# A change to a kernel

A Trainium2 kernel in raw Bass. Each change is traced through the code before it is run; then its result is given, and at the end why.

## The inputs

From the reference program:

~~~python
D_MODEL = 1024
BATCH = 1
SEQ = 256
DEPTH = 2
GRID_W = 64
N_EVEN = (DEPTH + 1) // 2
N_ODD = DEPTH // 2
D_FF = 4 * D_MODEL
NORM_EPS = 1e-6
SSD_HEAD_DIM = 64
SSD_WIDTH = D_MODEL
SSD_HEADS = SSD_WIDTH // SSD_HEAD_DIM
SSD_GROUPS = 2
SSD_STATE = 128
SSD_CONV = 5
SSD_CHUNK = 128
SSD_CONV_CH = SSD_WIDTH + 2 * SSD_GROUPS * SSD_STATE
NA_HEAD_DIM = 64
NA_WIDTH = D_MODEL
NA_HEADS = NA_WIDTH // NA_HEAD_DIM
NA_KH_MAX = 8
NA_KW = 16
AB_IN = SSD_WIDTH + SSD_CONV_CH + 2 * SSD_HEADS + 3 * NA_WIDTH
AB_MIX = SSD_WIDTH + NA_WIDTH
ML_HEADS = 8
ML_DV = 2 * D_MODEL // ML_HEADS
ML_DK = ML_DV // 2
ML_CHUNK = 128
ML_WIDTH = ML_HEADS * ML_DV
ML_QK = ML_HEADS * ML_DK
ML_IN = 2 * ML_QK + 2 * ML_WIDTH + 4 * ML_HEADS
_first_inputs = first_inputs
_narrow_inputs = first_inputs
DEPTH_2 = 1
N_MEM = 256
BRANCH_W = D_MODEL // 2
N_BRANCH = 3
MIX_W = N_BRANCH * BRANCH_W
FOX_HD = 64
FOX_HEADS = BRANCH_W // FOX_HD
FOX_W = FOX_HEADS * FOX_HD
Q_BLOCK = 128
S5_W = BRANCH_W
def setup_inputs(seed=0):
    out = dict(first_inputs(seed))
    for name, value in second_inputs(seed + 1).items():
        if name != "x":
            out[name + "_2"] = value
    return out
def setup_inputs(seed=0):
    import zlib
    import numpy as np
    out = dict(_drawn_inputs(seed))
    spreads = {}
    factors = {'norm_mix_2': 5.436,
     'fox_qnorm_2': 8.0,
     'fox_knorm_2': 8.0,
     's5_a_re_2': 64.0,
     's5_a_im_2': 49.024,
     's5_b_re_2': 64.0,
     's5_b_im_2': 64.0,
     's5_c_re_2': 64.0,
     's5_c_im_2': 64.0,
     's5_log_dt_2': 52.608,
     's5_b_glu_2': 64.0,
     'hg_onorm_2': 8.0,
     'norm_x_2': 8.0,
     'norm_mem_2': 8.0,
     'x_qnorm_2': 8.0,
     'x_knorm_2': 8.0,
     'norm_ffn_2': 16.251}
    for name, (base, spread) in spreads.items():
        noise = np.random.default_rng([zlib.crc32(name.encode()), seed]).standard_normal(out[name].shape)
        drawn = base * np.exp(spread * noise) if base else spread * noise
        out[name] = jnp.asarray(drawn.astype(out[name].dtype))
    for name, factor in factors.items():
        out[name] = (out[name] * factor).astype(out[name].dtype)
    return out
~~~

## The kernel

This version passes the check below. Parts that the changes do not touch are left out, as marked.

~~~python
from contextlib import ExitStack
import numpy as np
import concourse.bass as bass
from concourse import mybir
F32 = mybir.dt.float32
BF16 = mybir.dt.bfloat16
F32R = mybir.dt.float32r
I32 = mybir.dt.int32
ALU = mybir.AluOpType
ACT = mybir.ActivationFunctionType
AX = mybir.AxisListType.X
P = 128
TOK = 256
TT = TOK // P
D = 1024
KD = D // P
CK = 4
CN = 512
HI = 3
SPARE = 22912
# ... lines 21 to 30 left out
HGH = 4
# ... lines 32 to 40 left out
PRODUCTS = [
# ... lines 42 to 44 left out
    ("out0", "ab_w_out", 0, 16, groups("tok", 0, D)),
    ("up0", "mlp_w1", 0, KD, groups("feat", 0, FF1)),
    ("down0", "mlp_w2", 0, FF1 // P, groups("tok", 0, D)),
# ... lines 48 to 62 left out
    ("xo", "xo_2", 0, KD, groups("tok", 0, D)),
    ("gate_up", "w_gate_up_2", 0, KD,
     [("feat", [256 * j, 256 * j + P, FF2T * P + 256 * j, FF2T * P + 256 * j + P]) for j in range(FF2T // 2)]),
# ... lines 66 to 72 stand in the diff
    ada_groups(1, 0, 6)
def guest_groups(name):
    at = 0
    for other, places in GUESTS.items():
# ... lines 77 to 87 left out
ORDER.update({n: [(0, 0), (0, 1), (1, 0), (1, 1), (0, 2), (1, 2), (0, 3), (1, 3)] for n in ("out0", "out1")})
def stream_of(name):
# ... lines 90 to 95 left out
    after = list(zip(GUESTS.get(name, []), guest_groups(name)))
# ... lines 97 to 99 left out
    for e in range(-1, len(own)):
        out += own[e:e + 1] if e >= 0 else []
        for place, (kind, at) in after:
# ... lines 103 to 160 left out
    up, lo = np.where(f >= p, zero, full), np.where(f <= p, zero, full)
# ... lines 162 to 213 left out
def constants():
# ... lines 215 to 217 left out
    sel = (f[:, 0:64] % 32 == p % 32) & (f[:, 0:64] // 32 == p // 64)
    parts = {
        "ident": np.eye(P), "sel": sel * 1.0, "ones": np.ones((P, TOK)),
# ... lines 221 to 228 left out
    def __init__(self, sem, before):
        self.sem, self.before = sem, before
# ... lines 231 to 233 left out
    def __init__(self, eng, sem):
        self.eng, self.sem, self.n = eng, sem, 0
# ... lines 236 to 243 left out
    def __init__(self, tensor):
        self.t, self.at, self.size = tensor, 0, tensor.shape[1]
# ... lines 246 to 262 left out
    def __init__(self, f, hi, lo, made=None):
        self.f, self.hi, self.lo, self.made = f, hi, lo, made
# ... lines 265 to 269 left out
    def __init__(self, first, n, second):
        self.first, self.n, self.second = first, n, second
# ... lines 272 to 280 left out
class Core:
    def __init__(self, nc, ctx, params, consts, where_p, where_c):
# ... lines 283 to 289 left out
        self.sel = sb("sel_r", [P, 64], F32R)
# ... lines 291 to 311 left out
        self.guests = 0
        self.guest_took, self.guest_dots = self.sem("guest_took"), self.sem("guest_dots")
# ... lines 314 to 326 left out
        self.chunk_used = self.sem("chunk_used")
# ... lines 328 to 347 left out
    def __init__(self, k):
        self.k = k
# ... lines 350 to 398 left out
class MemRates(Stage):
    def __init__(self, k, rows, junk, small):
        super().__init__(k)
        self.rows, self.junk, self.small = rows, junk, small
        self.m = {n: k.mark(n, 1) for n in ("row_squares", "mem_rates")}
# ... lines 404 to 406 left out
    def scalar(self, act, st):
        act.wait_ge(self.k.mem_in, 16)
        for t in range(TT):
            ins = act.activation(self.junk[:, t, :], self.rows[:, t, :], ACT.Square, scale=1.0 / 32,
# ... lines 411 to 417 left out
    def vector(self, dve, st):
# ... lines 419 to 422 left out
        rstd(dve, st, s[:, 2:4], s[:, 4:6], s[:, 6:8], self.m["mem_rates"])
        yield
class MemTurn(Stage):
    def __init__(self, k, rows, hi, lo, norm, kept):
        super().__init__(k)
        self.rows, self.hi, self.lo, self.norm, self.kept = rows, hi, lo, norm, kept
        self.m = {n: k.mark(n, KD // 2) for n in ("turned_in", "turned_hi", "turned_lo")}
        self.stored = k.mark("mem_high_kept", 16)
# ... lines 431 to 436 stand in the diff
    def tensor(self, pe):
        k, m = self.k, self.m
        pe.wait_ge(k.mem_in, 16)
# ... lines 440 to 469 left out
    def __init__(self, k, turn, rates, kept_hi, kept, his, lo, rows):
        self.k, self.turn, self.kept_hi, self.kept, self.his, self.lo, self.rows = k, turn, kept_hi, kept, his, lo, rows
        self.rates = rates
        self.fetched, self.stored = k.mark("mem_high_in", 64), k.mark("mem_kept", 64)
# ... lines 474 to 485 left out
    def __init__(self, k, keep, rows):
        super().__init__(k)
        self.keep, self.rows = keep, rows
        self.fetched = [k.mark(f"mem_fetched{i}", 16) for i in range(2)]
# ... lines 490 to 493 left out
class FirstNorm(Stage):
    def __init__(self, k, scale, shift, xh, small):
        super().__init__(k)
        self.scale, self.shift, self.xh, self.small = scale, shift, xh, small
        self.m = {n: k.mark(n, c) for n, c in (("row_squares", 1), ("rate_in", 1), ("rows_scaled", TT),
                                               ("bank_turned", 4), ("turned_hi", KD), ("turned_lo", KD))}
# ... lines 500 to 525 left out
    def high(self, act, st, half):
        k, m = self.k, self.m
        act.wait_ge(k.guest_took, 2 * half + 2)
# ... lines 529 to 547 left out
class Inputs(Stage):
# ... lines 549 to 554 left out
    def vector(self, dve, st):
        k = self.k
        dve.wait_ge(k.inputs_in, 48)
        st(dve.tensor_copy(k.sel[:, :], k.con("sel")))
# ... lines 559 to 561 left out
    def __init__(self, k, src, nf, hi, lo, scale, ready, bank=4):
        super().__init__(k)
        self.src, self.nf, self.hi, self.lo, self.scale, self.ready, self.bank = src, nf, hi, lo, scale, ready, bank
        marks = {n: k.mark(n, nf // 2) for n in ("turned_in", "turned_hi", "turned_lo")}
        self.m = {**self.m, **marks}
# ... lines 567 to 607 left out
    def __init__(self, k, src, scale, ready, freed=(), fill=()):
        super().__init__(k, src, KD, k.h_hi, k.h_lo, scale, ready)
        self.freed, self.fill = freed, dict(fill)
# ... lines 611 to 654 left out
class LateNorm(TurnHalves):
    def __init__(self, k, gain, halves, junk, small, rate_row=None, fill=()):
        self.m = {"half_squares": k.mark("half_squares", 2)}
        if rate_row is not None:
            self.m.update({n: k.mark(n, 1) for n in ("rate_in", "rate_laid_out", "rate_row_in")})
        super().__init__(k, k.x, lambda f: gain[:, f:f + 1], lambda j: halves(j // 2), fill=fill)
        self.halves, self.junk, self.small, self.rate_row = halves, junk, small, rate_row
        self.mean = small[:, 4:6]
    def squares(self, act, half):
# ... lines 664 to 666 left out
        for t in range(TT):
            n = 2 * half + t
            ins = act.activation(self.junk[:, t, at], self.k.x[:, t, at], ACT.Square, accum_out=self.small[:, n:n + 1])
# ... lines 670 to 714 left out
class Product(Stage):
    def __init__(self, k, name, src, act_out, dve_out, act_after=None, dve_after=None, is_split=False,
                 guest=None, lead=()):
# ... lines 718 to 721 left out
        self.src, self.act_out, self.dve_out, self.guest = src, act_out, dve_out, guest
# ... lines 723 to 730 left out
        self.first_group, self.first_own = k.groups, len(k.split_chunk) + (2 if name in MEM_AT else 0)
# ... lines 732 to 769 left out
    def tensor(self, pe):
        k, src = self.k, self.src
        for stage in self.lead:
            stage.tensor(pe)
        for e, (c, i, j) in enumerate(self.own):
# ... lines 775 to 785 left out
            for kk in range(nk):
# ... lines 787 to 804 left out
                if kk == nk - 1:
                    mm.then_inc(k.chunk_used, 1)
# ... lines 807 to 814 left out
    def mem_part(self, pe, mem, j, kks):
        k, (c, s) = self.k, self.mem_chunks[j]
        bank = 2 * (self.mem_group % 2)
        hi, lo = mem.his[MEM_AT[self.name]], mem.lo
# ... lines 819 to 826 left out
        for kk in kks:
# ... lines 828 to 833 left out
            if kk == CK - 1:
                mm.then_inc(k.chunk_used, 1)
    def mem_on_act(self, act, mem):
        k = self.k
        act.wait_ge(k.chunk_used, self.mem_chunks[1][1] + 1)
        act.wait_ge(*mem.rates.m["mem_rates"].at(1))
        act.activation(mem.rows[:, 0, :], k.ps[:, 2 * (self.mem_group % 2), :], ACT.Identity,
                       scale=mem.rates.small[:, 4:5]).then_inc(k.act_took, 1)
    def mem_on_dve(self, dve, mem):
        k = self.k
        dve.wait_ge(k.chunk_used, self.mem_chunks[1][1] + 1)
        dve.wait_ge(*mem.rates.m["mem_rates"].at(1))
# ... lines 846 to 850 left out
    def narrow(self, pe, e, c):
        k, src, s = self.k, self.src, self.first_own + e
        pe.wait_ge(k.hi_done, s + 1)
        pe.wait_ge(k.lo_done, s + 1)
        for f in range(KD):
# ... lines 856 to 860 left out
            if f == KD - 1:
                mm.then_inc(k.chunk_used, 1)
# ... lines 863 to 897 left out
    def take_on_act(self, act, st, e):
# ... lines 899 to 901 left out
        act.wait_ge(self.k.chunk_used, self.first_own + e + 1)
# ... lines 903 to 913 left out
    def take_guests(self, dve, st, e):
        k = self.k
        for n, _ in self.guests_after.get(e, []):
            dve.wait_ge(k.guest_dots, 4 * n + 4)
            self.guest.take(dve, st, n).then_inc(k.guest_took, 1)
# ... lines 919 to 947 left out
    def take_on_dve(self, dve, st, e):
# ... lines 949 to 951 left out
        dve.wait_ge(self.k.chunk_used, self.first_own + e + 1)
# ... lines 953 to 958 left out
class FirstProduct(Product):
# ... lines 960 to 982 left out
    def take_opening(self, dve, st, n):
        dve.wait_ge(self.k.guest_dots, 4 * n + 4)
        self.guest.take(dve, st, n).then_inc(self.k.guest_took, 1)
# ... lines 986 to 1008 left out
def split_hi(k, act, upto):
    while k.split["act"] < min(upto, len(k.split_chunk)):
# ... lines 1011 to 1014 left out
        if s >= HI:
            act.wait_ge(k.chunk_used, s - HI + 1)
# ... lines 1017 to 1028 left out
    def __init__(self, k, *stages):
        super().__init__(k)
        self.stages, self.name = stages, stages[0].name
# ... lines 1032 to 1044 left out
    def __init__(self, k, main, *guests):
        super().__init__(k)
        self.main, self.guests = main, guests
# ... lines 1048 to 1067 left out
    def __init__(self, steps):
        self.steps, self.n = steps, 0
# ... lines 1070 to 1074 left out
def paced(parts, to_the_end=False):
    def due(q):
        if q is None:
            return None if to_the_end else parts[-1][1]
        n = parts[0][0]
        for n0, n1, q0, q1 in parts:
            if q > q0:
                n = n0 + -(-(n1 - n0) * min(q - q0, q1 - q0) // (q1 - q0))
        return n
    return due
class Threaded:
    def __init__(self, stage):
        self.stage, self.parts = stage, {}
    def on(self, who, program, *args):
        if who not in self.parts:
            self.parts[who] = Progress(program(*args))
        return self.parts[who]
class GainRow(Stage):
    def __init__(self, k, gain, row, bank, freed=()):
        super().__init__(k)
        self.gain, self.row, self.bank, self.freed = gain, row, bank, freed
        self.m = {n: k.mark(n, c) for n, c in (("gain_laid_out", 1), ("gain_row_in", 2))}
# ... lines 1097 to 1119 left out
class PostProduct(Product):
    def __init__(self, k, name, src, y, junk, small, guest=None):
        super().__init__(k, name, src, True, True, guest=guest)
        self.before_mem = None
        self.y, self.junk, self.small = y, junk, small
        self.m = {n: k.mark(n, 2) for n in ("post_squares", "post_rows")}
# ... lines 1126 to 1140 left out
    def squares_on_act(self, act, e):
# ... lines 1142 to 1144 left out
        act.wait_ge(k.chunk_used, self.first_own + e + 1)
        if i == 1:
            act.wait_ge(*self.m["post_squares"].at(1))
            act.wait_ge(k.act_took, k.act_groups[self.first_group + 1])
# ... lines 1149 to 1153 left out
    def rows_on_dve(self, dve, e):
# ... lines 1155 to 1158 left out
        dve.wait_ge(k.chunk_used, self.first_own + e + 1)
# ... lines 1160 to 1165 left out
class Join(Stage):
    def __init__(self, k, post, scale, shift, rate_row, bank, mem, next_ready=None):
        super().__init__(k)
        self.mem, self.next_ready = mem, next_ready
        self.post, self.scale, self.shift, self.rate_row, self.bank = post, scale, shift, rate_row, bank
        self.m = {n: k.mark(n, c) for n, c in (("post_rate_in", 2), ("x_joined", 4), ("half_squares", 2),
                                               ("rate_in", 2), ("rate_laid_out", 1), ("rate_row_in", 1),
                                               ("bank_turned", 4), ("rows_scaled", KD), ("turned_hi", KD),
                                               ("turned_lo", KD))}
# ... lines 1175 to 1203 left out
    def scalar(self, act, st):
        k, m, s, junk = self.k, self.m, self.post.small, self.post.junk
        self.post.squares_on_act(act, len(self.post.own) - 1)
        split_hi(k, act, self.product.first_own + 1)
        act.wait_ge(k.act_took, k.act_groups[self.post.first_group + 2])
# ... lines 1209 to 1266 left out
    def __init__(self, k, uo, n):
        super().__init__(k)
        self.uo, self.n = uo, n
        self.m = {name: k.mark(name, n) for name in ("hidden_hi", "hidden_lo")}
    def follow(self, up):
        self.first = up.first_group
# ... lines 1273 to 1315 left out
    def __init__(self, k, mods):
        self.k, self.mods = k, mods
# ... lines 1318 to 1348 left out
    def __init__(self, k, src, nf, dst, scale=None):
        super().__init__(k)
        self.src, self.nf, self.dst, self.scale = src, nf, dst, scale
        self.turned = k.mark("bank_turned", nf // 2)
# ... lines 1353 to 1383 left out
    def __init__(self, k, heads, w, q, keys, v, out, buf, table=None, lead=None):
# ... lines 1385 to 1390 left out
        self.small = buf.take(3, TT, 16)
# ... lines 1392 to 1481 left out
    def __init__(self, k, xp):
        super().__init__(k)
        self.xp = xp
# ... lines 1485 to 1495 left out
def in0_stage(k, xp, xc, zs, qT, kT, v, z_in, guest, norm, mem_stored):
    first = k.groups
# ... lines 1498 to 1513 left out
    def act_after(act, st, i):
        if i in (7, 8):
            at = 4 * (i - 7) + 2
            act.wait_ge(k.dve_took, k.dve_groups[first + i + 1])
            act.activation(zs[:, at:at + 2, :], zs[:, at:at + 2, :], ACT.Silu).then_inc(z_in.sem, 1)
# ... lines 1519 to 1532 left out
    def __init__(self, k, ssd):
        super().__init__(k)
        self.ssd = ssd
# ... lines 1536 to 1603 left out
class Ssd(Stage):
    def __init__(self, k, xp, xc, xt, cb, cs4, bias, tmp, e, in0):
        super().__init__(k)
        self.xp, self.xc, self.xt, self.cb, self.cs4, self.bias = xp, xc, xt, cb, cs4, bias
        self.tmp, self.e, self.first, self.narrow_in = tmp, e, in0.first_group, in0.narrow_in()
        self.m = {n: k.mark(n, c) for n, c in (
            ("biased", 1), ("log_in", 1), ("rates_in", 1), ("steps_in", 1), ("log_steps_in", 1), ("sums_in", 2),
            ("sums_hi", 1), ("sums_lo", 1), ("offsets_in", 1), ("offsets_turned", 1), ("offsets_taken", 1),
            ("first_tap", 3), ("convolved", 3), ("silu_in", 3), ("cb_in", 2), ("cb_taken", 2), ("x_turned", 4), ("x_taken", 4),
            ("decay_args", 2 * NH), ("decays_in", 2 * NH), ("weights_in", NH), ("head_out", NH), ("head_taken", NH // 2))}
    def tensor(self, pe):
# ... lines 1615 to 1639 left out
        def args(h, d):
# ... lines 1641 to 1645 left out
            pe.matmul(bank, k.sel[:, 32 * d + h:32 * d + h + 1].broadcast_to([P, P]),
# ... lines 1647 to 1759 left out
            yield
        take(NH // 2 - 1)
        yield
class SsdNorm(Stage):
    def __init__(self, k, xc, zs, zs_r, xc_r, rows, in0, z_in):
        super().__init__(k)
        self.first, self.guests, self.z_in = in0.first_group, k.guests, z_in
        self.xc, self.zs, self.zs_r, self.xc_r, self.rows = xc, zs, zs_r, xc_r, rows
        self.m = {n: k.mark(n, c) for n, c in (
            ("gated", 2), ("squared", 2), ("squares_summed", 1), ("squares_taken", 1), ("ssd_scaled", KD), ("mixed_hi", KD), ("mixed_lo", KD))}
    def made(self, f):
        return [self.m["mixed_hi"].at(f + 1), self.m["mixed_lo"].at(f + 1)]
    def tensor(self, pe):
        k, m = self.k, self.m
        yield
        pe.wait_ge(k.guest_took, self.guests)
        for f in range(KD):
            if f % 4 == 0:
                pe.wait_ge(*m["squared"].at(f // 4 + 1))
            mm = pe.matmul(k.ps[:, ADA, 0:TOK], k.con("ones")[:, 0:P], self.zs[:, f, :], start=f == 0, stop=f == KD - 1)
        mm.then_inc(m["squares_summed"].sem, 1)
        yield
# ... lines 1782 to 1797 left out
    def vector(self, dve, st):
        k, m = self.k, self.m
        dve.wait_ge(*self.z_in.at(2))
# ... lines 1801 to 1827 left out
    def __init__(self, k, table, bias, turn, rates):
        super().__init__(k)
        self.table, self.dram, self.turn, self.rates = table, bias, turn, rates
        self.loaded = [k.mark(f"na_table{i}", 32) for i in range(2)]
# ... lines 1832 to 1842 left out
class Neighbours(Stage):
    def __init__(self, k, q, keys, v, table, bias, sb, pt, small, hi, lo, ssd, norm, tables):
        super().__init__(k)
        self.q, self.keys, self.v, self.table, self.dram = q, keys, v, table, bias
        self.sb, self.pt, self.small, self.hi, self.lo, self.ssd, self.norm = sb, pt, small, hi, lo, ssd, norm
        self.m = {n: k.mark(n, NH) for n in ("scores_in", "maxima_in", "probs_in", "shares_in", "probs_turned",
                                             "probs_taken", "heads_out")}
        self.m.update({n: k.mark(n, NH // 2) for n in ("heads_hi", "heads_lo")})
        self.loaded = tables.loaded
# ... lines 1852 to 1966 left out
class GatePrep(Stage):
    def follow(self, in1):
        self.narrow_in = in1.narrow_in()
    def __init__(self, k, tmp, negm, acol, floor):
        super().__init__(k)
        self.tmp, self.negm, self.acol, self.floor = tmp, negm, acol, floor
        self.m = {n: k.mark(n, c) for n, c in (("biased", 1), ("log_in", 1), ("sums_in", 1), ("sums_turned", 1),
                                               ("gates_split", 2), ("gates_in", 2),
                                               ("negated", 1), ("gates_hi", 1))}
# ... lines 1976 to 2003 left out
    def vector(self, dve, st):
# ... lines 2005 to 2032 left out
        for at in (0, 32):
            dve.tensor_tensor(parts(self.negm[64 + at:96 + at, :]), twice(tmp[at:at + 32, 1, :]),
                              parts(self.negm[at:at + 32, :]).bitcast(F32), ALU.subtract) \
               .then_inc(m["gates_split"].sem, 1)
        yield
class Mlstm(Stage):
    def __init__(self, k, qT, kT, v, o, sel, gate, h, e, sc, small, junk, hi, lo, first, guests, o_in):
        super().__init__(k)
        self.qT, self.kT, self.v, self.o, self.sel, self.gate = qT, kT, v, o, sel, gate
        self.h, self.e, self.sc, self.small, self.junk = h, e, sc, small, junk
        self.hi, self.lo, self.first, self.guests, self.o_in = hi, lo, first, guests, o_in
        self.steps = [("cell", i) for i in range(5)] + [("norm", 0), ("cell", 5), ("turn", 0), ("cell", 6), ("turn", 1),
                      ("cell", 7), ("cell", 8), ("norm", 1), ("cell", 9), ("turn", 2), ("cell", 10), ("turn", 3)]
        self.steps += [("cell", i) for i in range(11, 2 * MH + 1)]
        self.steps += [("norm", 2), ("turn", 4), ("turn", 5), ("norm", 3), ("turn", 6), ("turn", 7)]
        self.m = {n: k.mark(n, c) for n, c in (
# ... lines 2049 to 2061 left out
    def tensor(self, pe):
        k, m = self.k, self.m
        def cell(i, turns):
            h, d = i // 2, i % 2
            if d == 0:
# ... lines 2067 to 2071 left out
                for s in range(2):
                    mm = pe.matmul(k.ps[:, 5, s * TOK:(s + 1) * TOK], self.kT[:, h, s * P:(s + 1) * P],
                                   self.qT[:, h, :], start=True, stop=True)
# ... lines 2075 to 2077 left out
            else:
                pe.wait_ge(*self.gate.m["gates_split"].at(2))
            c = 32 * d + h
            bank = k.ps[:, 4, 0:3 * P]
            pe.matmul(bank, self.sel[:, c:c + 1].broadcast_to([P, P]), self.gate.negm[:, P * (1 - d):P * (4 - d)],
                      start=True, stop=False)
            pe.matmul(bank, k.mask_bf[:, 10 * P:11 * P], k.mask_bf[:, 3 * P * d:3 * P * (d + 1)],
                      start=False, stop=True).then_inc(m["ml_args"].sem, 1)
        def out(i):
            h, d = i // 2, i % 2
            if i == 0:
                pe.wait_ge(k.guest_took, self.guests)
                pe.wait_ge(*self.gate.m["gates_in"].at(2))
            if i % 4 == 0:
                self.took(pe, (2, 3, 8, 9)[i // 4])
            pe.wait_ge(*m["ml_weights"].at(i + 1))
            if i >= 1:
                pe.wait_ge(*m["ml_heads"].at(2 * i))
# ... lines 2096 to 2117 left out
        for kind, i in self.steps:
            if kind == "cell":
                if i < 2 * MH:
                    cell(i, turns)
# ... lines 2122 to 2128 left out
    def scalar(self, act, st):
        k, m = self.k, self.m
        act.wait_ge(*self.after.kept_at(1))
        for kind, i in self.steps:
            if kind == "cell" and i < 2 * MH:
                h, d = i // 2, i % 2
                act.wait_ge(*m["ml_args"].at(i + 1))
                if i == 0:
                    act.wait_ge(*self.gate.m["gates_in"].at(2))
# ... lines 2138 to 2141 left out
                act.activation(e[:, 0:cut], ps[:, 0:cut], ACT.Exp, bias=self.gate.acol[:, 0, c:c + 1])
                act.activation(e[:, cut:3 * P], ps[:, cut:3 * P], ACT.Exp, bias=self.gate.acol[:, 1, c:c + 1]) \
                   .then_inc(m["ml_decays"].sem, 1)
            elif kind == "norm":
                act.wait_ge(*m["ml_heads"].at(8 * i + 8))
                for n in range(4):
                    t, h = n // 2, 2 * i + n % 2
                    ins = act.activation(self.junk[:, n, :], self.h[:, t, h * MDV:(h + 1) * MDV], ACT.Square,
# ... lines 2150 to 2157 left out
    def vector(self, dve, st):
        k, m, sm = self.k, self.m, self.small
        def weigh(i):
            h, d = i // 2, i % 2
            sc = self.sc[:, h % 2, :]
            if d == 0:
                dve.wait_ge(*m["ml_products"].at(h + 1))
                dve.tensor_copy(sc, k.ps[:, 5, :]).then_inc(m["ml_copied"].sem, 1)
# ... lines 2166 to 2168 left out
            if d == 0:
                st(dve.tensor_tensor(e[:, 0:TOK], e[:, 0:TOK], sc[:, 0:TOK], ALU.mult))
                ins = dve.tensor_tensor(e[:, TOK:3 * P], e[:, TOK:3 * P], sc[:, 3 * P:4 * P], ALU.mult)
            else:
                st(dve.tensor_tensor(e[:, 0:P], e[:, 0:P], sc[:, 0:P], ALU.mult))
                ins = dve.tensor_tensor(e[:, P:3 * P], e[:, P:3 * P], sc[:, TOK:4 * P], ALU.mult)
            ins.then_inc(m["ml_weights"].sem, 1)
        def take(i):
            h, d = i // 2, i % 2
            c = 32 * d + h
            a, b = sm[:, 0, 2 * (i % 2):2 * (i % 2) + 2], sm[:, 1, 2 * (i % 2):2 * (i % 2) + 2]
# ... lines 2180 to 2185 left out
            st(dve.tensor_tensor(a, a, self.gate.floor[:, :, c], ALU.max))
# ... lines 2187 to 2197 left out
        dve.wait_ge(*self.after.kept_at(1))
        for kind, i in self.steps:
            if kind == "cell":
# ... lines 2201 to 2204 left out
            elif kind == "norm":
                at = slice(4 * i, 4 * i + 4)
                dve.wait_ge(*m["head_squares"].at(i + 1))
                st(dve.tensor_scalar(sm[:, 3, at], sm[:, 2, at], 1.0 / MDV, EPS, ALU.mult, ALU.add))
                rstd(dve, st, sm[:, 3, at], sm[:, 4, at], sm[:, 5, at])
                self.took(dve, (4, 5, 10, 11)[i])
                dve.wait_ge(*self.o_in.at(i + 1))
                for n in range(4):
                    t, h = n // 2, 2 * i + n % 2
                    dst = self.h[:, t, h * MDV:(h + 1) * MDV]
                    dve.scalar_tensor_tensor(dst, dst, sm[:, 4, 4 * i + n:4 * i + n + 1],
# ... lines 2216 to 2224 left out
def layer1_stages(k, mods, base, small, guest, post, mem, more, next_ready):
# ... lines 2226 to 2228 left out
    qT, kT = ar.take(8, TOK), ar.take(8, TOK)
# ... lines 2230 to 2239 left out
    sm = ar.take(6, 16)
    sc = ar.take(2, 4 * P)
    gain_row = ar.take(1, D)[:, 0, :]
    assert ar.at <= SPARE
    negm, sel = k.arena_lo[:, at_negm:at_negm + 4 * P], k.arena_lo[:, at_negm + 4 * P:at_negm + 4 * P + 64]
    hi = [k.arena_lo[:, at_q + n * 8 * TOK:at_q + (n + 1) * 8 * TOK].rearrange("p (f c) -> p f c", c=TOK)
          for n in range(2)]
    lo = k.arena_lo[:, at_v:at_v + TT * MH * (MDV + 2)].rearrange("p (t a c) -> p t a c", t=TT, a=MH // 2)
    lo = lo[:, :, :, 0:2 * TOK].rearrange("p t a (f c) -> p t a f c", c=TOK)
    junk = tmp[:, 0:4, :]
    y, junk2 = region(k, at_o).take(TT, D), region(k, at_o + TT * D).take(2, CN)
    class Columns(Stage):
        def vector(self, dve, st):
# ... lines 2253 to 2255 left out
            st(dve.tensor_tensor(sel, ident[:, 0:64], ident[:, 64:P], ALU.add))
# ... lines 2257 to 2260 left out
    first = k.groups + 1
    o_in = k.mark("output_gates_in", 4)
    def act_out(act, st, i, bank):
        kind, n = order[i]
        if kind == "q":
            return act.activation(qT[:, 4 * n:4 * n + 2, :], pairs(bank), ACT.Identity, scale=MDK ** -0.5)
        if kind == "k":
            return act.activation(kT[:, 4 * n:4 * n + 2, :], pairs(bank), ACT.Identity)
# ... lines 2269 to 2271 left out
    def dve_out(dve, st, i, bank):
        kind, n = order[i]
        if kind == "q":
            return dve.tensor_scalar(qT[:, 4 * n + 2:4 * n + 4, :], pairs(bank), MDK ** -0.5, None, ALU.mult)
        if kind == "k":
            return dve.tensor_copy(kT[:, 4 * n + 2:4 * n + 4, :], pairs(bank))
# ... lines 2278 to 2280 left out
    def act_after(act, st, i):
        kind, n = order[i]
        if kind == "o":
            act.wait_ge(k.dve_took, k.dve_groups[first + i + 1])
            act.activation(o[:, 1, n * CN:(n + 1) * CN], o[:, 1, n * CN:(n + 1) * CN], ACT.Sigmoid) \
               .then_inc(o_in.sem, 1)
    join = Join(k, post, mods[1][:, 1, :], mods[1][:, 0, :], region(k, post.at_row).take(1, TOK)[:, 0, :],
                spare_pair(k), mem)
    gate = GatePrep(k, tmp, negm, acol, floor)
    in1 = Product(k, "in1", Operand(None, k.h_hi, k.h_lo, join.made), act_out, dve_out, act_after, None, guest=guest,
                  lead=(join, Columns(k)))
    in1.end_fill = 4
    join.follow(in1)
    gate.follow(in1)
    cell = Mlstm(k, qT, kT, v, o, sel, gate, h, e, sc, sm, junk, hi, lo, first, k.guests, o_in)
    cell.after = mem
    out1 = PostProduct(k, "out1", cell, y, junk2, small, guest)
    out1.at_row = at_o
    out1.before_mem = mem, 2, [cell.m["mixed_hi"].at(2 * MH), cell.m["mixed_lo"].at(2 * MH)]
    gain = GainRow(k, mods[1][:, 2, :], gain_row, 4, out1.before_mem[2])
    out1.follow(gain)
    tail = Threaded(cell)
    stages = [
        Woven(k, in1, (Threaded(gate), paced([(0, 5, 8, 23)])),
              (tail, paced([(0, 11, 36, 68), (11, 13, 68, 74), (13, 18, 76, 86), (18, 23, 86, 100)]))),
        Woven(k, out1, (tail, paced([(23, 29, 0, 12)], True)), (Threaded(gain), paced([(0, 2, 14, 18)]))),
    ]
    mlp_stage, down1 = mlp(k, 1, mods[1], base, small, guest, out1, mem, more, next_ready)
    return stages + [mlp_stage], down1
class HeadScale(Stage):
    def __init__(self, k, y, heads, w, factor, sq, small, extra=None):
        super().__init__(k)
        self.y, self.heads, self.w, self.factor, self.extra = y, heads, w, factor, extra
        self.sq, self.small = sq, small
# ... lines 2315 to 2325 left out
        for lo, hi, f in self.factor:
# ... lines 2327 to 2337 left out
    def __init__(self, k, tmp, negc, in2):
        super().__init__(k)
        self.tmp, self.negc, self.narrow_in = tmp, negc, in2.narrow_in()
        self.m = {n: k.mark(n, 1) for n in ("forget_biased", "forget_log_in", "forget_summed")}
# ... lines 2342 to 2365 left out
class S5Prep(Stage):
    def __init__(self, k, v, bb, spread, bT, mag, turns):
        super().__init__(k)
        self.v, self.bb, self.spread, self.bT, self.mag, self.turns = v, bb, spread, bT, mag, turns
        self.m = {"phase": k.mark("s5_phase", 2), "exp": k.mark("s5_exp", 2), "sin": k.mark("s5_sin", 2),
                  "spread": k.mark("s5_spread", 4), "turned": k.mark("s5_turned", 2), "taken": k.mark("s5_taken", 2)}
    def scalar(self, act, st):
        k, m, v = self.k, self.m, self.v
        act.wait_ge(*self.after.kept_at(2))
# ... lines 2375 to 2474 left out
class S5(Stage):
    def __init__(self, k, uT, bT, mag, turns, cs, n, r, cos, sn, ab, g, h, b2, z, first, gate):
# ... lines 2477 to 2479 left out
        self.first, self.gate = first, gate
# ... lines 2481 to 2484 left out
    def tensor(self, pe):
        k, m = self.k, self.m
        yield
        def drive(i):
            if i == 0:
                pe.wait_ge(k.act_took, k.act_groups[self.first + 1])
                pe.wait_ge(k.dve_took, k.dve_groups[self.first + 1])
                pe.wait_ge(*self.gate.m["forget_biased"].at(1))
# ... lines 2493 to 2524 left out
    def scalar(self, act, st):
        k, m = self.k, self.m
        def tables(i):
# ... lines 2528 to 2539 left out
        tables(0)
# ... lines 2541 to 2564 left out
    def vector(self, dve, st):
# ... lines 2566 to 2568 left out
        dve.wait_ge(*self.after.kept_at(3))
# ... lines 2570 to 2626 left out
    def __init__(self, k, f, key, b, tmp, first):
        super().__init__(k)
        self.f, self.key, self.b, self.tmp, self.first = f, key, b, tmp, first
        self.m = {n: k.mark(n, c) for n, c in (("hg_log_in", 1), ("hg_summed", 2 * HGH), ("hg_key_in", 1))}
# ... lines 2631 to 2664 left out
        self.first, self.s5 = in2, s5
# ... lines 2666 to 2804 left out
    def __init__(self, k, qk, sq, small, qkT, in2, hgrn):
        super().__init__(k)
        self.qk, self.sq, self.small, self.qkT, self.first, self.hgrn = qk, sq, small, qkT, in2, hgrn
        self.m = {n: k.mark(n, c) for n, c in (("qk_squares", TT), ("fox_rates", 1), ("qk_scaled", TT),
                                               ("fox_turned", 4), ("fox_qk", 4))}
# ... lines 2810 to 2866 left out
class Fox(Stage):
    def __init__(self, k, qkT, negc, v, sb, pt, small, hi, lo, in2, prep, gate, hg_norm):
        super().__init__(k)
        self.qkT, self.negc, self.v, self.sb, self.pt, self.small = qkT, negc, v, sb, pt, small
        self.hi, self.lo, self.first, self.prep, self.gate, self.hg_norm = hi, lo, in2, prep, gate, hg_norm
        self.m = {n: k.mark(n, FOXH) for n in ("scores_in", "maxima_in", "probs_in", "shares_in", "probs_turned",
                                               "probs_taken", "heads_out")}
        self.m.update({n: k.mark(n, FOXH // 2) for n in ("heads_hi", "heads_lo")})
    def made(self, f):
        return [self.m["heads_hi"].at(f + 1), self.m["heads_lo"].at(f + 1)]
    def tensor(self, pe):
# ... lines 2878 to 2920 left out
        pe.wait_ge(*self.gate.m["forget_summed"].at(1))
# ... lines 2922 to 2980 left out
    first = k.groups + 1
# ... lines 2982 to 3002 left out
    def __init__(self, k, gl, first):
        super().__init__(k)
        self.gl, self.first, self.opened = gl, first, k.mark("gates_opened", 3)
# ... lines 3006 to 3022 left out
    def __init__(self, k, name, src, take, lead=()):
        super().__init__(k, name, src, None, None, lead=lead)
        self.take = take
# ... lines 3026 to 3045 left out
    def __init__(self, k, uo, side, rate_row, norm):
        super().__init__(k)
        self.uo, self.side, self.rate_row, self.norm = uo, side, rate_row, norm
        self.n = FF2T // 2
        self.m = {n: k.mark(n, self.n) for n in ("swi_silu", "gated_product", "hidden_hi", "hidden_lo")}
# ... lines 3051 to 3090 left out
    def __init__(self, k, o, gate, junk, small, hi, lo, hgrn):
        super().__init__(k)
        self.o, self.gate, self.junk, self.small, self.hi, self.lo = o, gate, junk, small, hi, lo
        self.hgrn = hgrn
        self.m = {n: k.mark(n, c) for n, c in (("head_squares", 1), ("head_gated", 1), ("heads_turned", 2),
                                               ("mixed_hi", 2), ("mixed_lo", 2))}
# ... lines 3097 to 3150 left out
    def __init__(self, k, z, zo, s5):
        super().__init__(k)
        self.z, self.zo, self.s5 = z, zo, s5
        self.m = {n: k.mark(n, 1) for n in ("glu_hi", "glu_lo")}
# ... lines 3155 to 3166 left out
class GluTail(Stage):
    def __init__(self, k, gate, z, z_hi, z_lo, hi, lo, glu_in):
        super().__init__(k)
        self.gate, self.z, self.z_hi, self.z_lo, self.hi, self.lo, self.glu_in = gate, z, z_hi, z_lo, hi, lo, glu_in
        self.m = {n: k.mark(n, 1) for n in ("glu_whole", "gated_product", "glu_hi", "glu_lo")}
# ... lines 3172 to 3176 left out
    def scalar(self, act, st):
# ... lines 3178 to 3180 left out
        act.activation(self.hi, self.gate, ACT.Identity).then_inc(self.m["glu_hi"].sem, 1)
        yield
        yield
    def vector(self, dve, st):
# ... lines 3185 to 3189 left out
        dve.tensor_tensor(self.gate, self.gate, self.z, ALU.mult).then_inc(m["gated_product"].sem, 1)
# ... lines 3191 to 3193 left out
        dve.tensor_tensor(self.lo, self.gate, self.hi.bitcast(F32), ALU.subtract).then_inc(m["glu_lo"].sem, 1)
        yield
class KeyNorm(Stage):
    def __init__(self, k, rows, junk, small, kT, fetch, hg_norm):
        super().__init__(k)
        self.rows, self.junk, self.small, self.kT, self.fetch, self.hg_norm = rows, junk, small, kT, fetch, hg_norm
        self.m = {n: k.mark(n, c) for n, c in (("qk_squares", 1), ("qk_scaled", 1), ("bank_turned", 4), ("key_in", 4))}
# ... lines 3201 to 3267 left out
    def __init__(self, k, qT, sqT, kT, v, sb, pt, small, hi, lo, key_norm, eps):
        super().__init__(k)
        self.eps = eps
        self.qT, self.sqT, self.kT, self.v, self.sb, self.pt = qT, sqT, kT, v, sb, pt
        self.small, self.hi, self.lo, self.key_norm = small, hi, lo, key_norm
        self.m = {n: k.mark(n, c) for n, c in (("xa_sums", 2), ("xa_rates", 2), ("scores_in", 4), ("maxima_in", 4),
                                               ("probs_in", 4), ("shares_in", 4), ("probs_turned", 4), ("probs_taken", 4),
                                               ("heads_out", 4), ("heads_hi", 4), ("heads_lo", 4))}
    def follow(self, queries, fetch):
        self.first, self.fetch = queries.first_group, fetch
# ... lines 3278 to 3435 left out
def block2_stages(k, base, small, keep, s5, post):
# ... lines 3437 to 3443 left out
    hi, hg = ar.take(TT, 512), ar.take(TT, 512)
# ... lines 3445 to 3471 left out
    sm, sm4 = k.fox_small[:, 0:96].rearrange("p (a t h) -> p a t h", a=3, t=TT), \
        k.fox_small[:, 96:224].rearrange("p (a t h) -> p a t h", a=4, t=TT)
    view = lambda at, lo: (k.arena_lo if lo else k.arena.t)[:, at:at + 4 * TOK].rearrange("p (a b) -> p a b", b=TOK)
    first = k.groups + 1
# ... lines 3476 to 3478 left out
    gate = ForgetGate(k, tmp, negc, in2)
    s5_stage = S5(k, suT, bT, mag, turns, cs, n, r, cos, sn, ab, g, h, b2, z, first, gate)
    s5_stage.after = keep
# ... lines 3482 to 3485 left out
    junk = region(k, work + 4 * TOK * 4).take(TT * HGH, P)
# ... lines 3487 to 3491 left out
    hg_norm = HgNorm(k, ho, hg, junk, small[:, 16:48].rearrange("p (a b) -> p a b", a=4), view(at_su + 8 * TOK, True),
                     view(at_hi, True), hgrn)
    fox = Fox(k, qkT, negc, fv, sb, pt, sm, view(at_fqk, True), view(at_fqk + 4 * TOK, True), first, prep, gate, hg_norm)
# ... lines 3495 to 3519 left out
    kT = region(k, at_k).take(KD, TOK)
    key_norm = KeyNorm(k, xk, junk4, small[:, 48:80].rearrange("p (a b) -> p a b", a=4), kT, fetch, hg_norm)
# ... lines 3522 to 3526 left out
    merged = TurnHalves(k, gl[:, :, 0:D], None,
                        lambda j: [(k.dve_took, k.dve_groups[fox_out.first_group + j // 2 + 1])],
                        [key_norm.m["key_in"].at(4)])
    mix_out = DveProduct(k, "mix_out", Operand(None, k.h_hi, k.h_lo, merged.made), add_to_x(k))
    halves = lambda product: lambda half: [(k.dve_took, k.dve_groups[product.first_group + half + 1])]
# ... lines 3532 to 3535 left out
    qT, sqT, xa_sb, xa_pt = xa_buf.take(KD, TOK), xa_buf.take(KD, TOK), xa_buf.take(2, TT, TOK), xa_buf.take(2, 2, TOK)
    cross = CrossAttention(k, qT, sqT, kT, xv, xa_sb, xa_pt,
# ... lines 3538 to 3549 left out
    swi.first = gate_up.first_group
    swi_down = DveProduct(k, "swi_down", Operand(None, uo.hi, uo.lo, swi.made), add_to_x(k))
    k.result_groups = swi_down.first_group
    q0 = CK * len(in2.own)
    later = lambda parts: [(n0, n1, q0 + a, q0 + b) for n0, n1, a, b in parts]
    return [
        Woven(k, Chain(k, in2, glu, hg_out, s5_out, fox_out, mix_out, queries, xo, gate_up, swi_down),
              (Threaded(gate), paced([(0, 3, 8, 14)])), (Threaded(s5_stage), paced([(0, 21, 12, 70)])),
              (Threaded(hg_prep), paced([(0, 1, 56, 57), (1, 3, 57, 66)])),
              (Threaded(hgrn), paced([(0, 21, 70, 94)])),
              (Threaded(hg_norm), paced([(0, 1, 97, 98), (1, 2, 103, 104), (2, 3, 107, 108), (3, 4, 108, 109)])),
              (Threaded(prep), paced([(0, 3, 94, 101), (3, 4, 101, 102), (4, 6, 109, 111)])),
              (Threaded(glu_split), paced([(0, 1, 109, 110)])),
              (Threaded(gates), paced([(0, 2, 102, 104), (2, 3, q0 + 4, q0 + 5)])),
              (Threaded(fox), paced([(0, 12, 111, q0 + 19)])),
              (Threaded(glu_tail), paced(later([(0, 4, 5, 12)]))),
              (Threaded(key_norm), paced(later([(0, 1, -4, -3), (1, 2, 10, 11), (2, 3, 12, 13), (3, 4, 21, 22),
                                                (4, 5, 22, 23)]))),
              (Threaded(merged), paced(later([(0, 2, 25, 27), (2, 4, 31, 33)]))),
              (Threaded(norm_x), paced(later([(0, 2, 41, 43), (2, 4, 44, 46), (4, 5, 46, 48)]))),
              (Threaded(cross), paced(later([(0, 4, 56, 60), (4, 8, 60, 68)]))),
              (Threaded(norm_ffn), paced(later([(0, 2, 73, 75), (2, 4, 77, 79), (4, 5, 81, 82)]))),
              (Threaded(swi), paced(later([(0, 1, 89, 90), (1, 11, 93, 173), (11, 12, 167, 171)]), True))),
    ]
def all_stages(k, bias, kept, kept_hi):
    ar = k.arena
    small, mods = ar.take(1, 96)[:, 0, :], [ar.take(6, KD) for _ in range(2)]
# ... lines 3577 to 3587 left out
    qT, kT, v = ar.take(KD, TOK), ar.take(KD, TOK), ar.take(TT, D)
# ... lines 3589 to 3612 left out
    y, junk = region(k, at_c).take(TT, D), region(k, at_c + TT * D).take(2, CN)
    gain_row = region(k, at_c + 3 * D).take(1, D)[:, 0, :]
    z_in = k.mark("z_gate_in", 2)
    first_norm = FirstNorm(k, mods[0][:, 1, :], mods[0][:, 0, :], region(k, at_t).take(TT, D), small[:, 8:16])
    mem_rows = region(k, at_t).take(TT, D)
    mem_lo = ring2(SPARE, KD, TOK, True)
    mem_turn = MemTurn(k, mem_rows, ring2(at_z, KD, TOK, True), mem_lo, first_norm, kept_hi)
    mem_rates = MemRates(k, mem_rows, region(k, SPARE).take(TT, D), k.fox_small[:, 0:8])
    at_m = base + 2 * 32 * TOK + 2 * TT * D
# ... lines 3622 to 3627 stand in the diff
    na = Neighbours(k, lambda h, t: qT[64 * (h % 2):64 * (h % 2) + 64, h // 2, t * P:(t + 1) * P],
# ... lines 3629 to 3647 stand in the diff
    mlp_stage, down0 = mlp(k, 0, mods[0], base, small, Conditions(k, mods), out0, mem)
    stages.append(mlp_stage)
    at_s5 = ARENA - 1024
    s5 = ar.t[:, at_s5:].rearrange("p (c n) -> p c n", c=2), mods[0][:, 0:2, :].rearrange("p a b -> p (a b)"), \
        mods[0][:, 2:4, :].rearrange("p a b -> p (a b)")
# ... lines 3653 to 3658 left out
    prep.after = mem
    layer1, down1 = layer1_stages(k, mods, base, small, Conditions(k, mods), down0, mem,
                                  [(Threaded(prep), paced([(0, 10, 72, 120)], True))],
# ... lines 3662 to 3665 left out
def mlp(k, layer, mod, base, small, guest, post, mem, more=(), next_ready=lambda: []):
# ... lines 3667 to 3669 left out
    y, junk, gain_row = ar.take(TT, D), ar.take(2, CN), ar.take(1, D)[:, 0, :]
# ... lines 3671 to 3673 left out
    if layer == 0:
        gain = GainRow(k, mod[:, 5, :], gain_row, 4, [(k.guest_took, len(FIRST_PARTS) + 8)])
        join = Join(k, post, mod[:, 4, :], mod[:, 3, :], row, spare, mem, next_ready)
    else:
        gain = GainRow(k, mod[:, 5, :], gain_row, 6, [(k.guest_took, len(GUEST_GROUPS))])
        join = Join(k, post, mod[:, 4, :], mod[:, 3, :], row, spare, mem, next_ready)
    threads = [(Threaded(gain), paced([(0, 2, 68, 72)]))]
# ... lines 3681 to 3683 left out
    down = PostProduct(k, f"down{layer}", Operand(None, uo.hi, uo.lo, hidden.made), y, junk, small, guest)
    down.at_row = base + 2 * 32 * TOK
    down.follow(gain)
    return Woven(k, Chain(k, up, down), (Threaded(hidden), paced([(0, 8, 9, 73)])), *threads, *more), down
def program(nc, x, stream, params, consts, mem, masks, bias, cond, out, where_p, where_c):
    with ExitStack() as ctx:
        k = Core(nc, ctx, params.shape[1], consts.shape[1], where_p, where_c)
        kept = nc.dram_tensor("kept", (2, P, TT, D), F32).ap()
        kept_hi = nc.dram_tensor("kept_hi", (P, KD, TOK), F32).ap()
# ... lines 3693 to 3702 left out
        def _(sp):
# ... lines 3704 to 3711 left out
                load(c, c)
                if c == 1:
                    sp.dma_start(k.x[:, :, :], x[0].rearrange("(t p) d -> p t d", p=P)).then_inc(k.x_in, 16)
# ... lines 3715 to 3721 stand in the diff
            for half in range(2):
                at = slice(half * CN, (half + 1) * CN)
                sp.wait_ge(k.dve_took, k.dve_groups[k.result_groups + half + 1])
# ... lines 3725 to 3768 left out
~~~

## The check

Each version is built for the chip and then run in the instruction-level simulator with its race detector on. The run must end, and the outputs must be finite and agree with the reference within bounds. A version can fail by a data race, a semaphore race, a deadlock, NaN or inf, wrong values, a read of memory that it has not written, or a refusal by the build. The simulator fills memory that was never written with NaN and refuses most reads of bytes that still belong to an earlier tile.

## Change 1, to the kernel above

~~~diff
--- before.py
+++ after.py
@@ -66,7 +66,8 @@
     ("swi_down", "w_down_2", 0, FF2T, groups("tok", 0, D)),
 ]
 MEM_AT = {"up0": 0, "in1": 1, "up1": 2, "in2": 3}
-GUESTS = {"in0": [-1, -1, 0, 0, 2, 5, 8, 11, 14, 17], "up0": [1, 3, 5, 7, 9, 11], "down0": [1, 4, 7, 10, 13],
+GUESTS = {"in0": [-1, -1, 0, 0, 12, 16, 20], "out0": [4, 6, 7],
+          "up0": [1, 3, 5, 7, 9, 11], "down0": [1, 4, 7, 10, 13],
           "out1": [3], "up1": [3, 9]}
 FIRST_PARTS = [(0, 0), (1, 0), (0, 1), (1, 1)]
 GUEST_GROUPS = [ada_groups(0, part, part + 1)[half] for part, half in FIRST_PARTS] + ada_groups(0, 2, 6) + \
@@ -431,6 +432,7 @@
     def gpsimd(self, pool, st):
         k = self.k
         pool.wait_ge(*self.norm.m["bank_turned"].at(4))
+        pool.wait_ge(k.chunk_used, self.after)
         pool.dma_start(self.rows, k.mem_dram).then_inc(k.mem_in, 16)
         pool.wait_ge(*self.m["turned_hi"].at(KD // 2))
         pool.dma_start(self.kept, self.hi).then_inc(self.stored.sem, 16)
@@ -3622,6 +3624,7 @@
     mem_his = [ring2(at, KD, TOK, True) for at in (at_m, at_m, base + 8 * D, at_m)]
     mem = MemGroups(k, mem_turn, mem_rates, kept_hi, kept, mem_his, mem_lo, region(k, at_m).take(TT, CN))
     tables = BiasLoad(k, table, bias, mem_turn, mem_rates)
+    mem_turn.after = 4
     in0 = in0_stage(k, xp, xc, zs, qT, kT, v, z_in, Conditions(k, mods), first_norm, mem_turn.stored)
     ssd = Ssd(k, xp, xc, xt, cb, cs4, biases, tmp, e, in0)
     norm = SsdNorm(k, xc[:, 0:KD, :], zs, ring2(at_z, KD, TOK, True), ring2(at_x, KD, TOK, True), rows, in0, z_in)
@@ -3629,19 +3632,19 @@
                     lambda h: kT[64 * (h % 2):64 * (h % 2) + 64, h // 2, :],
                     lambda h, s: v[:, s, h * HP:(h + 1) * HP], table, bias, na_sb, na_pt, na_small, na_hi, na_lo, ssd, norm, tables)
     src = Joined(Operand(None, norm.zs_r, norm.xc_r, norm.made), KD, Operand(None, na_hi, na_lo, na.made))
-    out0 = PostProduct(k, "out0", src, y, junk, small)
+    out0 = PostProduct(k, "out0", src, y, junk, small, Conditions(k, mods))
     out0.at_row = at_c
     out0.before_mem = mem, 0, [na.m["heads_lo"].at(NH // 2), na.m["probs_taken"].at(NH)]
     gain = GainRow(k, mods[0][:, 2, :], gain_row, 4, [na.m["maxima_in"].at(NH)])
     out0.follow(gain)
-    steps_due = paced([(0, 7, 8, 36)])
+    steps_due = paced([(0, 7, 11, 36)])
     ssd_due = paced([(0, 7, 15, 22), (7, 13, 22, 29), (13, 19, 29, 36), (19, 21, 38, 40), (21, 54, 40, 76)])
     norm_due, na_in, na_out = paced([(0, 4, 76, 84)]), paced([(0, 6, 81, 92)]), paced([(6, 19, 0, 24)], True)
     tail = Threaded(na)
     stages += [
-        Woven(k, in0, (Threaded(Inputs(k)), paced([(0, 1, 6, 7)])),
-              (Threaded(mem_rates), paced([(0, 2, 6, 10)])), (Threaded(mem_turn), paced([(0, 4, 6, 14)])),
-              (Threaded(tables), paced([(0, 1, 16, 17)])),
+        Woven(k, in0, (Threaded(Inputs(k)), paced([(0, 1, 10, 11)])),
+              (Threaded(mem_rates), paced([(0, 2, 17, 19)])), (Threaded(mem_turn), paced([(0, 4, 17, 25)])),
+              (Threaded(tables), paced([(0, 1, 28, 29)])),
               (Threaded(SsdSteps(k, ssd)), steps_due), (Threaded(ssd), ssd_due), (Threaded(norm), norm_due), (tail, na_in)),
         Woven(k, out0, (tail, na_out), (Threaded(gain), paced([(0, 2, 24, 27)]))),
     ]
@@ -3715,7 +3718,7 @@
             for c in range(RING, k.chunks):
                 sp.wait_ge(*k.release[c - RING])
                 load(c, c % RING)
-                if c == 10:
+                if c == 13:
                     sp.dma_start(k.par_all[:, first:], params[:, first:]).then_inc(k.inputs_in, 16)
                     sp.dma_start(k.con_all[:, early:], consts[:, early:]).then_inc(k.inputs_in, 16)
                     sp.dma_start(k.mask_bits[:, :], masks).then_inc(k.inputs_in, 16)
~~~

### Trace

1. The diff, in order.
 - `GUESTS`: in0 goes from ten entries, last one 17, to seven, last one 20; out0 gains `[4, 6, 7]`. This touches the conditioning dots, bank `ADA`, `guest_dots`, `guest_took`, and the columns of `mods[0]`.
 - `MemTurn.gpsimd`: a new wait on `chunk_used` at `self.after` before the load of `self.rows`.
 - `mem_turn.after = 4`.
 - `out0` receives a `Conditions` guest.
 - Pacing in the in0 weave: `Inputs` 6..7 becomes 10..11, `mem_rates` 17..19, `mem_turn` 17..25, `tables` 28..29, steps 11..36. `ssd_due`, `norm_due` and `na_in` stay.
 - The SP load of parameters, constants and masks moves from c == 10 to c == 13.

2. Guest numbering. The old list gives in0 guests 0 to 9. The new one gives in0 guests 0 to 6 and out0 guests 7, 8, 9, so up0 still begins at 10. `GUEST_GROUPS` begins with four first parts (parts 0 and 1), then `ada_groups(0, 2, 6)`. Part 2 is therefore guests 4 and 5, part 3 is 6 and 7, part 4 is 8 and 9, part 5 is 10 and 11. The constant `len(FIRST_PARTS) + 8` = 12 in `mlp` still means that part 5 is complete. That numbering closes.

3. Part 2 for out0's gain row: guests 4 and 5 sit after own chunks 12 and 16 of in0. `GainRow` in out0 runs at q 24..27 of the next weave, after both. No fault appears.

4. The new pool wait. Is `chunk_used` >= 4 reachable before anything blocks on `mem_in`? `paced` with (0, 4, 17, 25) yields 0 for q <= 17 and ceil(4*1/8) = 1 at q = 18. Each own chunk takes CK = 4 ticks, as `q0 = CK * len(in2.own)` shows. At q = 18 the PE is inside own chunk 4, with chunks 0..3 issued and `mm.then_inc(k.chunk_used, 1)` done four times. The wait in `MemTurn.tensor`, `pe.wait_ge(k.mem_in, 16)`, therefore follows the increments that the pool needs. `MemRates.scalar` starts at q = 18 as well. This closes as far as the printed lines go.

5. The later load. `dve.wait_ge(k.inputs_in, 48)` moves to q = 11 and SP issues the loads once chunk 13 is admitted by `release[13 - RING]`. RING and the release entries are left out, so no finding rests on this.

6. in0's pacing axis. `AB_IN` = 1024 + 1536 + 32 + 3072 = 5664 columns: eleven 512-wide groups plus a 32-column narrow one. K is 8 tiles, so each full group is two chunks of CK = 4, giving 22 chunks, plus the narrow one: 23. 4*23 = 92, which is exactly the end of `na_in = paced([(0, 6, 81, 92)])`. So q counts four ticks per own chunk and guests add none.

7. Who waits for in0's guests within in0? `SsdNorm.__init__` has `self.guests = k.guests`, and `norm` is built after `in0_stage`. With in0 now holding seven guests, the value is 7 (it was 10). `SsdNorm.tensor` reads
 `yield`
 `pe.wait_ge(k.guest_took, self.guests)`
 and then writes bank `ADA` with the ones matmuls. The wait protects the bank from the guests' dots. It sits on the PE queue.

8. When is this wait placed on the PE queue? `norm_due` = (0, 4, 76, 84), unchanged. At q = 77, ceil(4*1/8) = 1: the first step ends at the bare `yield`. At q = 78, ceil(8/8) = 1. At q = 79, ceil(12/8) = 2: the second step runs, containing the wait. 79 lies in own chunk 19 (ticks 76..80).

9. When are the guests' dots issued on the same queue? The stream and the product place a guest after own chunk e. Under the old list the last one is e = 17, finished by q = 72, ahead of 79. Under the new list guest 6 is at e = 20, whose own matmuls end at q = 84. The dots of guest 6 are therefore later in PE program order than the wait at q = 79.

10. Can `guest_took` reach 7 by another route? For guest 6 its increment is `self.guest.take(dve, st, n).then_inc(k.guest_took, 1)` in `take_guests`, preceded by `dve.wait_ge(k.guest_dots, 4 * n + 4)`. For n = 6 this wants 28 dots. Guests 0..5 (e = -1, -1, 0, 0, 12, 16) give 24 and a `guest_took` of 6. The remaining four come from PE instructions behind the PE's own wait for 7. PE waits for DVE and DVE for PE: a cycle. The Trainium skill's "Debugging Trainium Hangs" lists an unsatisfiable set of semaphore waits as a usual cause of a hang.

11. Does the conclusion depend on a tick or a step off by one? If the wait belonged to step 3 it would be due at q = 81 (ceil(20/8) = 3), and for step 4 at q = 83 (ceil(28/8) = 4). All lie before q = 84. If the narrow product consumed no ticks and came before chunk 20, chunk 20 would end at q = 80, still after 79. The body of `Woven` and the exact accounting of `k.guests` are left out; the old schedule (72 before 79) and the 92-tick end agree with this reading.

12. out0's guests. Number 9 follows e = 7, the last own chunk. `Join.scalar` handles the last chunk through `squares_on_act(act, len(self.post.own) - 1)`. Whether the DVE calls `take_guests` for that chunk, and whether `Join` waits for part 4, stands in lines left out. It would matter only later.

13. Memory overlap. `mem_turn` (q 18..24) now coincides with `ssd` steps 1..7 (q 16..22) rather than preceding them. Their banks and `at_t` neighbours are left out, so a race there can be neither shown nor excluded.

14. Weighing. The certain fault is the PE's wait for `guest_took` >= 7 ahead of its own dots for guest 6. It holds on every schedule, because both are on one queue in program order. Possible troubles around `mem_turn` come earlier but rest on unseen lines. The forecast is a deadlock within in0, near own chunk 19.

Verdict before the run: it deadlocks (chance of passing: 7 in 100).

### Result

The version deadlocked.

~~~text
DeadlockException: Deadlock detected!
simulate(): machine quiescent with 10 timeline(s) still parked — deadlock:
  Core 0: DVE waits for PE, PE waits for DVE.
  Core 0: DVE is stuck at I-12851 (TensorScalarPtr, kernel.py:1812): squares_summed (Sem163) is 0 and must be >= 1. PE I-1824 (Matmult, kernel.py:1781) would add 1, but comes 8 instructions after I-1815, where PE is stuck.
  Core 0: PE is stuck at I-1815 (EventSemaphore, just before kernel.py:1781): guest_took (Sem104) is 6 and must be >= 7. DVE I-12944 (TensorTensor, kernel.py:1332) would add 1, but comes 65 instructions after I-12851, where DVE is stuck; 17 more instructions would add to it.
  Core 0: ACT is stuck at I-10825 (Activation, kernel.py:1923): maxima_in (Sem169) is 0 and must be >= 1. DVE I-12879 (TensorScalarPtr, kernel.py:1962) would add 1, but comes 17 instructions after I-12851, where DVE is stuck; 27 more instructions would add to it.
  Core 0: PL is stuck at I-15741 (EventSemaphore, just before kernel.py:479): stage_done (Sem117) is 0 and must be >= 3. ACT I-10889 (Drain, just before kernel.py:1912) would add 1, but comes 39 instructions after I-10825, where ACT is stuck; 20 more instructions would add to it.
  Core 0: SP is stuck at I-135 (DMACopy, kernel.py:3711): chunk_used (Sem114) is 19 and must be >= 20. PE I-1830 (Matmult, kern
~~~

## Trying a fix

Steps 7 to 10 found PE's wait, and the message shows the cycle: PE stops at I-1815 with guest_took at 6 of 7, while DVE at I-12851 waits for squares_summed. A repair can put guest 6 before the norm's wait; place 17, the old last place, does so and keeps seven guests.

~~~diff
--- before.py
+++ after.py
@@ -67,5 +67,5 @@
 ]
 MEM_AT = {"up0": 0, "in1": 1, "up1": 2, "in2": 3}
-GUESTS = {"in0": [-1, -1, 0, 0, 12, 16, 20], "out0": [4, 6, 7],
+GUESTS = {"in0": [-1, -1, 0, 0, 12, 16, 17], "out0": [4, 6, 7],
           "up0": [1, 3, 5, 7, 9, 11], "down0": [1, 4, 7, 10, 13],
           "out1": [3], "up1": [3, 9]}
~~~

With guest 6 after own chunk 17, its four dots and its take precede the norm's steps on PE and DVE, so guest_took reaches 7. The count of guests is unchanged. The hidden risk lies in out0: bank ADA may still serve the neighbours, guest 9 follows the last chunk, and Join reads parts 3 and 4 soon afterwards. Those left-out lines keep the odds moderate. Chance of passing: 50 in 100.

The patched version failed with a data race.

~~~text
RaceCondition: Single-core race (core 0)
WRITE(ring_at_49) without proper synchronization with prior op WRITE(ring_at_49) which is DVE instruction #210, but this WRITE is only synchronized with DVE instructions through #207. The current op is SDMA packets on HWDGE queue of SP (qSPDynamicHW) engines 0,1,2,3,4,5,6,7,8,9,10,11,12,13,14,15 (#42 on engine 0).
Prior Instruction I-12803 : DVE TENSOR_TENSOR_REDUCE out=[dt.float32@ring_at_49_set+1024:[[14336, 128], [1, 1024]], dt.float32@arena_at_53_set+119:[[25984, 128], [1, 1]]] in=[dt.float32@ring_at_49_set+1024:[[14336, 128], [1, 1024]], dt.float32@arena_at_53_set+24960:[[25984, 128], [1, 1024]], 0, 1] isa_opcode=174 verify=True op_name=TENSOR_TENSOR_REDUCE rd1_en=True subdim=0 shape=CustomDveShape.TTSS imm2=0.0 row=1 perf_max=0 stateful=False 
[cut]
~~~

### A second try, on top of the first

The first fault is gone, and its patch exposed another: place 17 stands directly behind 16. Instruction I-12803 writes arena column 119, which is 96 + 2 * 8 + 7, the last column of part 2, so it is the last dot of guest 5. SP reloads that ring slot while synchronized only through DVE instruction #207, not #210. Likely the slot's release counts guest_dots, which the next guest's early dots can fill. The message is cut before naming that wait. A repair can keep neighbouring guests apart: places 8, 11, 14, 17 passed originally. The same slip stands in out0 at 6, 7; two guests at 4, 6 keep the spacing of up0 and leave its last chunk free. Guest 7 moves back to in0.

~~~diff
--- before.py
+++ after.py
@@ -67,5 +67,5 @@
 ]
 MEM_AT = {"up0": 0, "in1": 1, "up1": 2, "in2": 3}
-GUESTS = {"in0": [-1, -1, 0, 0, 12, 16, 17], "out0": [4, 6, 7],
+GUESTS = {"in0": [-1, -1, 0, 0, 8, 11, 14, 17], "out0": [4, 6],
           "up0": [1, 3, 5, 7, 9, 11], "down0": [1, 4, 7, 10, 13],
           "out1": [3], "up1": [3, 9]}
~~~

The total stays at ten before up0, and all eight guests of in0 are issued before the norm's wait, which becomes 8. Spacing of three in in0 and two in out0 matches places that passed elsewhere. The risk is that the race has another source, such as a wait tied to group parity, or that out0's guests collide with the neighbours' bank or with the use of part 4 in Join. Both rest on left-out lines. Chance of passing: 48 in 100.

The patched version passed the check.

The patched version's pass confirms that eight guests meet the norm's wait, not why the race went; it was not run on a chip. The patch cures the deadlock, but takes out0 from three guests to two and restores places 8, 11, 14, 17. "The first fault is gone" was not yet shown: I-12803 precedes I-12851. The `guest_dots` reading guessed at left-out lines, and so did the spacing rule drawn from it; no run tested out0's places alone. The first try set the dots of guest 6 before the norm on PE and DVE, but the race message shows such dots on DVE.

## Why change 1 failed

The deciding rule comes from the code and the message: a queue that runs in order cannot be made to wait, directly or through another queue, for work placed behind its own wait. The take of guest 6 stands on DVE behind the norm's step that needs the sums PE is holding back, which alone closes the cycle. Before the change the last in0 guest followed chunk 17, ahead of the norm, so the wait for 10 could be met. A chip would hang too, since the Trainium skill names unsatisfiable waits as a cause of hangs.

The race has its own rule: a ring slot may be reloaded only after a wait that covers the last instruction using it. Where a wait asks for at least a count of increments that each add 1, as here, an increment it did not mean to count is safe only if ordered after the wait or after the increments that it counted. That such an increment, from the guest directly behind, let the reload through is likely; the release entries are left out.

The trace in hindsight. The forecast of a deadlock near own chunk 19 was right. Steps 7 and 8 decided it: seven guests are counted, and the wait falls due at tick 79. Steps 9 and 10 put the dots on PE, yet the race message shows a dot of guest 5 as a DVE instruction. The deadlock message has DVE parked earlier, at `squares_summed`, so the cycle closes there without any dots on PE. Step 14 repeats the slip when it sets the PE's wait ahead of "its own dots" and calls both one queue; the cycle runs through DVE. Step 7 says that the wait protects bank `ADA` from the guests' dots, and step 1 ties the dots to that bank, but the dot in the message writes the ring and an arena column, not PSUM. What the wait protects is not printed; its count and its place are.

Steps 5, 11, 12 and 13 leaned on left-out lines. The patched version keeps the later loads of step 5 and the `mem_turn` overlap of step 13, so neither fails the check. It no longer has the guest after out0's last chunk, so its pass leaves step 12's question open.

To carry over. When a change moves guest work later in an in-order queue, recompute every wait that counts all guests built so far, on that queue or on one that it waits for, and compare its due tick with the tick of the last guest. When a guest is moved either way, check too that the wait that releases its ring slot still covers its last dot, since increments from work next to it may fill a count that was meant for that dot.
